# A change to a kernel

A Trainium2 kernel in Tile. Each change is traced through the code before it is run; then its result is given, and at the end why.

## The inputs

From the reference program:

~~~python
D_MODEL = 1024
BATCH = 1
SEQ = 1024
DEPTH = 1
CHUNK = 64
W_LRU = D_MODEL
LRU_HEADS = 16
LRU_HEAD_DIM = W_LRU // LRU_HEADS
CONV_WIDTH = 4
LRU_C = 8.0
W_POOL = D_MODEL
POOL_WINDOWS = (2, 4, 8, 16)
POOL_GROUPS = len(POOL_WINDOWS)
POOL_GROUP_DIM = W_POOL // POOL_GROUPS
LN_EPS = 1e-5
DEEPNORM_ALPHA = (2.0 * DEPTH) ** 0.25
DEEPNORM_BETA = (8.0 * DEPTH) ** -0.25
IN_WIDTH = 2 * W_LRU + 2 * W_POOL + 2 * D_MODEL
kernel_name = "hybrid_rglru_multiscale_pool_gated"
_drawn_inputs = setup_inputs
def setup_inputs(seed: int = 0) -> dict:
    key = jax.random.key(seed)
    ks = jax.random.split(key, 20)
    f32 = jnp.float32
    x = jax.random.normal(ks[0], (BATCH, SEQ, D_MODEL), f32)
    w_in = jax.random.normal(ks[1], (DEPTH, D_MODEL, IN_WIDTH), f32) * D_MODEL ** -0.5
    b_in = 0.01 * jax.random.normal(ks[2], (DEPTH, IN_WIDTH), f32)
    conv_w = jax.random.normal(ks[3], (DEPTH, CONV_WIDTH, W_LRU), f32) * CONV_WIDTH ** -0.5
    conv_b = 0.01 * jax.random.normal(ks[4], (DEPTH, W_LRU), f32)
    w_rgate = jax.random.normal(ks[5], (DEPTH, LRU_HEADS, LRU_HEAD_DIM, LRU_HEAD_DIM), f32) * LRU_HEAD_DIM ** -0.5
    b_rgate = 0.01 * jax.random.normal(ks[6], (DEPTH, W_LRU), f32)
    w_igate = jax.random.normal(ks[7], (DEPTH, LRU_HEADS, LRU_HEAD_DIM, LRU_HEAD_DIM), f32) * LRU_HEAD_DIM ** -0.5
    b_igate = 0.01 * jax.random.normal(ks[8], (DEPTH, W_LRU), f32)
    a_c = jax.random.uniform(ks[9], (DEPTH, W_LRU), f32, 0.9, 0.999)
    sig = a_c ** (1.0 / LRU_C)
    lru_lambda = jnp.log(sig) - jnp.log1p(-sig)
    w_pool = jax.random.normal(ks[10], (DEPTH, POOL_GROUPS, POOL_GROUP_DIM, POOL_GROUP_DIM), f32) * POOL_GROUP_DIM ** -0.5
    b_pool = 0.01 * jax.random.normal(ks[11], (DEPTH, W_POOL), f32)
    pool_scale = 1.0 + 0.1 * jax.random.normal(ks[12], (DEPTH, W_POOL), f32)
    w_proj_a = jax.random.normal(ks[13], (DEPTH, W_LRU, D_MODEL), f32) * (W_LRU ** -0.5 * DEEPNORM_BETA)
    w_proj_b = jax.random.normal(ks[14], (DEPTH, W_POOL, D_MODEL), f32) * (W_POOL ** -0.5 * DEEPNORM_BETA)
    w_out = jax.random.normal(ks[15], (DEPTH, D_MODEL, D_MODEL), f32) * (D_MODEL ** -0.5 * DEEPNORM_BETA)
    b_out = 0.01 * jax.random.normal(ks[16], (DEPTH, D_MODEL), f32)
    ln_gain = 1.0 + 0.02 * jax.random.normal(ks[17], (DEPTH, D_MODEL), f32)
    ln_bias = 0.02 * jax.random.normal(ks[18], (DEPTH, D_MODEL), f32)
    return {"x": x, "w_in": w_in, "b_in": b_in, "conv_w": conv_w, "conv_b": conv_b,
            "w_rgate": w_rgate, "b_rgate": b_rgate, "w_igate": w_igate, "b_igate": b_igate,
            "lru_lambda": lru_lambda, "w_pool": w_pool, "b_pool": b_pool, "pool_scale": pool_scale,
            "w_proj_a": w_proj_a, "w_proj_b": w_proj_b, "w_out": w_out, "b_out": b_out,
            "ln_gain": ln_gain, "ln_bias": ln_bias}
def setup_inputs(seed=0):
    import zlib
    import numpy as np
    out = dict(_drawn_inputs(seed))
    spreads = {}
    factors = {'b_in': 8.0,
     'conv_b': 8.0,
     'w_rgate': 2.686,
     'b_rgate': 200.0,
     'b_igate': 200.0,
     'b_pool': 8.0,
     'pool_scale': 6.966,
     'b_out': 6.838,
     'ln_gain': 23.812,
     'ln_bias': 24.028}
    for name, (base, spread) in spreads.items():
        noise = np.random.default_rng([zlib.crc32(name.encode()), seed]).standard_normal(out[name].shape)
        drawn = base * np.exp(spread * noise) if base else spread * noise
        out[name] = __import__('jax').numpy.asarray(drawn.astype(out[name].dtype))
    for name, factor in factors.items():
        out[name] = (out[name] * factor).astype(out[name].dtype)
    return out
~~~

## The kernel

This version passes the check below.

~~~python
from contextlib import ExitStack
import concourse.bass as bass
import concourse.tile as tile
from concourse import mybir
from concourse._compat import with_exitstack
F32 = mybir.dt.float32
F32R = mybir.dt.float32r
AF = mybir.ActivationFunctionType
ALU = mybir.AluOpType
P = 128
S = 1024
D = 1024
NK = D // P
H = 512
ALPHA = 2.0 ** 0.25
LRU_C = 8.0
EPS = 1e-5
WINDOWS = (2, 4, 8, 16)
PAD = 16
WARM = 8
NW = 14
NWORK = 10
FIRST = 100000
AHEAD = 500
C_BIN = 0
C_CONVB = 48
C_CONVW = 56
C_BR = 88
C_BI = 96
C_LAM = 104
C_BP = 112
C_PS = 120
NPC = 128
@with_exitstack
def layer_kernel(ctx: ExitStack, tc: tile.TileContext, xq, x, w_in, par, wg, w_pool, wpa, wpb, w_out, rows, out):
    nc = tc.nc
    def pool(name, bufs, space=None):
        kw = {} if space is None else {"space": space}
        return ctx.enter_context(tc.tile_pool(name=name, bufs=bufs, **kw))
    const = pool("const", 1)
    xpool = pool("xpool", 28)
    wpool = pool("wpool", NW)
    kpool = pool("kpool", NWORK)
    epool = pool("epool", 4)
    gpool = pool("gpool", 2)
    psum = pool("psum", 8, bass.MemoryType.PSUM)
    dram = pool("dram", 8, bass.MemoryType.DRAM)
    def xt(name, dt=F32R, shape=(P, 2, H)):
        return xpool.tile(list(shape), dt, tag="x", name=name)
    def wt(name, dt=F32R, shape=(P, 2, H)):
        return wpool.tile(list(shape), dt, tag="w", name=name)
    def kt(name, dt=F32, w=S):
        return kpool.tile([P, w], dt, tag="k", name=name)
    def et(name):
        return epool.tile([P, H], F32, tag="e", name=name)
    def bank(name):
        return psum.tile([P, H], F32, tag="ps", name=name)
    def spill(name):
        return dram.tile([P, S], F32, tag=name, name=name)
    ctx.enter_context(tc.manual_schedule(engines={mybir.EngineType.PE}))
    HALF = [slice(0, H), slice(H, S)]
    V, A = nc.vector, nc.scalar
    par_sb = const.tile([P, NPC], F32, name="par_sb")
    def pcol(base, c):
        return par_sb[:, base + c:base + c + 1]
    def split(raw, hi, lo):
        A.copy(hi, raw)
        V.tensor_tensor(lo, raw, hi.bitcast(F32), ALU.subtract)
    def passes(ps, w, m, first, last):
        (wh, wl), (mh, ml) = w, m
        for i, (a, b) in enumerate(((wh, mh), (wh, ml), (wl, mh))):
            nc.tensor.matmul(ps, a, b, start=first and i == 0, stop=last and i == 2, skip_group_check=True)
    KQ = 4
    class Weights:
        def __init__(self, name, w1, w2):
            self.name, self.out, self.tiles = name, {}, {}
            self.ra, self.rb = wt(f"ra_{name}", F32), wt(f"rb_{name}", F32)
            nc.sync.dma_start(self.ra, w1)
            nc.sync.dma_start(self.rb, w2)
        def pair(self, tag, js):
            hi, lo = self.tiles[tag] = wt(f"{tag}h_{self.name}"), wt(f"{tag}l_{self.name}")
            for i, j in enumerate(js):
                self.out[j] = (hi[:, i, :], lo[:, i, :])
            return hi, lo
        def split(self, tag, raw, js):
            split(raw, *self.pair(tag, js))
        def sums67(self):
            ra, rb = self.ra, self.rb
            self.p23, self.p14 = wt(f"p23_{self.name}", F32), wt(f"p14_{self.name}", F32)
            V.tensor_tensor(self.p14[:, 0, :], rb[:, 0, :], rb[:, 1, :], ALU.add)
            V.tensor_tensor(self.p23[:, 0, :], self.p14[:, 0, :], ra[:, 0, :], ALU.add)
            V.tensor_tensor(self.p23[:, 1, :], ra[:, 0, :], rb[:, 0, :], ALU.add)
        def sum53(self):
            V.tensor_tensor(self.p14[:, 1, :], self.p23[:, 0, :], self.ra[:, 1, :], ALU.add)
        def split4(self):
            hl = wt(f"wd_{self.name}")
            split(self.rb[:, 1, :], hl[:, 0, :], hl[:, 1, :])
            self.out[4] = (hl[:, 0, :], hl[:, 1, :])
        def step(self, js):
            if js == "12":
                self.split("wa", self.ra, (1, 2))
            elif js == "67":
                self.sums67()
                self.split("wb", self.p23, (6, 7))
            elif js == "53":
                self.sum53()
                self.split("wc", self.p14, (5, 3))
            else:
                self.split4()
    def product(ps, w, X, j, first, last):
        for q in range(KQ):
            sl = slice(q * P, (q + 1) * P)
            passes(ps, (w[j][0][:, sl], w[j][1][:, sl]), X[j][q], first and q == 0, last and q == KQ - 1)
    class Group:
        def __init__(self, name, w, X, *takes):
            self.name, self.w, self.X, self.takes = name, w, X, takes
        def mul(self, ps, j, first, last):
            product(ps, self.w, self.X, j, first, last)
        def copied(self, n, ps):
            t = et(f"{n}_{self.name}")
            with tc.high_priority(offset=FIRST):
                A.copy(t, ps)
            return t
        def take(self, i, *args):
            with tc.high_priority(offset=FIRST):
                self.takes[i](*args)
        def m1(self):
            self.a = bank(f"a_{self.name}")
            self.mul(self.a, 1, True, False)
            self.t1 = self.copied("m1", self.a)
        def m2(self):
            e = bank(f"e_{self.name}")
            self.mul(e, 2, True, True)
            self.take(0, e, self.t1)
        def m6(self):
            self.mul(self.a, 6, False, False)
            self.u2 = self.copied("u2", self.a)
        def m7(self):
            self.c = bank(f"c_{self.name}")
            self.mul(self.c, 7, True, False)
            self.t7 = self.copied("m7", self.c)
        def m5(self):
            self.mul(self.a, 5, False, False)
            self.take(3, self.a, self.t7)
        def m4(self):
            self.mul(self.c, 4, False, True)
            self.take(2, self.c, self.u2)
        def m3(self):
            self.mul(self.a, 3, False, True)
            self.take(1, self.a)
        def sums(self, between):
            self.m7()
            between()
            self.a = bank(f"a_{self.name}")
            self.mul(self.a, 6, True, False)
            self.u2 = self.copied("u2", self.a)
            self.m4()
            self.m5()
        def rest1(self):
            b = bank(f"b_{self.name}")
            self.mul(b, 1, True, True)
            self.t1 = self.copied("m1", b)
            with tc.high_priority(offset=FIRST):
                self.takes[4](self.t1)
        def rest3(self):
            self.mul(self.a, 3, False, True)
            self.take(1, self.a, self.t1)
    XA, ZA, XB, ZB, GA, GB = (8 * i for i in range(6))
    order = [("G", 0)]
    for c in range(6):
        order += [("A", c), ("G", c + 1)]
    order += [("A", 6), ("G", 7), ("A", 7)] + [("B", c) for c in range(NK)]
    def blocks_of(kind, c):
        if kind == "A":
            return XA + c, ZA + c
        if kind == "B":
            return XB + c, ZB + c
        sec = GA if c < 4 else GB
        return sec + c % 4, sec + c % 4 + 4
    def weights_steps(i):
        kind, c = order[i]
        n1, n2 = blocks_of(kind, c)
        return Weights(f"{kind}{c}", w_in[n1], w_in[n2])
    def load_group(i):
        with tc.high_priority(offset=AHEAD):
            w = weights_steps(i)
            for js in ("67", "53", "4", "12") if i >= len(order) - 2 else ("12", "67", "4", "53"):
                w.step(js)
        return w.out
    gw = {}
    def load_g(c):
        raw = gpool.tile([P, P], F32, tag="gr", name=f"gr{c}")
        hi = gpool.tile([P, P], F32R, tag="gh", name=f"gh{c}")
        lo = gpool.tile([P, P], F32R, tag="gl", name=f"gl{c}")
        nc.sync.dma_start(raw, wg[c])
        split(raw, hi, lo)
        gw[c] = hi, lo
    HEAD = [slice(0, 64), slice(64, 128)]
    LO, HI = HEAD
    sc_a = const.tile([P, 8], F32, name="sc_a")
    sc_t = const.tile([P, 8], F32, name="sc_t")
    def both(t, m1):
        for sl in HALF:
            V.tensor_tensor(t[:, sl], t[:, sl], m1, ALU.add)
    ya_d = [None] * NK
    def a_outputs(c):
        xp, zt = kt(f"xp{c}", w=S + 3), kt(f"z{c}")
        V.memset(xp[:, 0:3], 0.0)
        def c11(ps, m1):
            V.scalar_tensor_tensor(xp[:, 3:3 + H], ps, pcol(C_BIN + XA, c), m1, ALU.add, ALU.add)
        def c12(ps, rest=None):
            if rest is None:
                A.activation(xp[:, 3 + H:], ps, AF.Identity, bias=pcol(C_BIN + XA, c))
            else:
                V.scalar_tensor_tensor(xp[:, 3 + H:], ps, pcol(C_BIN + XA, c), rest, ALU.add, ALU.add)
        def c21(ps, u2):
            V.tensor_tensor(zt[:, HALF[0]], ps, u2, ALU.add)
        def c22(ps, m7):
            V.tensor_tensor(zt[:, HALF[1]], ps, m7, ALU.add)
        def c2(m1):
            both(zt, m1)
        return (xp, zt), (c11, c12, c21, c22, c2)
    def a_front(c, xp, zt):
        xc = kt(f"xc{c}")
        V.tensor_scalar(xc, xp[:, 0:S], pcol(C_CONVW, 4 * c), pcol(C_CONVB, c), ALU.mult, ALU.add)
        for j in range(1, 4):
            V.scalar_tensor_tensor(xc, xp[:, j:j + S], pcol(C_CONVW, 4 * c + j), xc, ALU.mult, ALU.add)
        xh, xl = kt(f"xch{c}", F32R), kt(f"xcl{c}", F32R)
        split(xc, xh, xl)
        A.activation(zt, zt, AF.Silu, bias=pcol(C_BIN + ZA, c), scale=-1.0)
        return xc, xh, xl
    def a_gates(c, xc, xh, xl, sz):
        gh, gl = gw[c]
        if c + 1 < NK:
            load_g(c + 1)
        r, i = kt(f"r{c}"), kt(f"i{c}")
        for h in range(2):
            pg = [bank(f"ps_g{c}_{h}_{n}") for n in range(2)]
            for k, (w, m) in enumerate(((gh, xh), (gh, xl), (gl, xh))):
                for n in range(2):
                    nc.tensor.matmul(pg[n], w[HEAD[n], :], m[HEAD[n], HALF[h]], start=k == 0, stop=k == 2)
            for t, half, ps, s, cb in ((r, LO, pg[0], LO, C_BR), (r, HI, pg[1], HI, C_BR),
                                       (i, LO, pg[0], HI, C_BI), (i, HI, pg[1], LO, C_BI)):
                A.activation(t[half, HALF[h]], ps[s], AF.Sigmoid, bias=par_sb[s, cb + c:cb + c + 1])
        a = kt(f"a{c}")
        A.activation(a, r, AF.Exp, scale=sc_a[:, c:c + 1])
        t = r
        A.activation(t, r, AF.Tanh, scale=sc_t[:, c:c + 1])
        V.tensor_tensor(i, i, xc, ALU.mult)
        V.scalar_tensor_tensor(i, a, 1.0, i, ALU.add, ALU.mult)
        V.scalar_tensor_tensor(a, a, 1.0, t, ALU.add, ALU.mult)
        V.tensor_scalar(a, a, -1.0, 1.0, ALU.mult, ALU.add)
        A.activation(t, t, AF.Sqrt)
        V.tensor_tensor(i, i, t, ALU.mult)
        hs = t
        V.tensor_tensor_scan(hs, a, i, 0.0, ALU.mult, ALU.add)
        V.tensor_tensor(hs, hs, sz, ALU.mult)
        ya_d[c] = spill(f"ya{c}")
        nc.sync.dma_start(ya_d[c], hs)
    sg_d = {}
    def g_outputs(sec, d):
        t = [kt(f"sg{sec}_{d + 4 * i}") for i in range(2)]
        def done(i, h, src, scale):
            A.activation(t[i][:, HALF[h]], src, AF.Sigmoid, bias=pcol(C_BIN + sec, d + 4 * i), scale=scale)
        def c11(ps, m1):
            V.tensor_tensor(t[0][:, HALF[0]], ps, m1, ALU.add)
        def c12(ps, rest=None):
            if rest is not None:
                V.tensor_tensor(rest, ps, rest, ALU.add)
                ps = rest
            done(0, 1, ps, 1.0)
        def c21(ps, u2):
            V.tensor_tensor(t[1][:, HALF[0]], ps, u2, ALU.add)
        def c22(ps, m7):
            V.tensor_tensor(t[1][:, HALF[1]], ps, m7, ALU.add)
        def store(i):
            sg_d[sec, d + 4 * i] = spill(f"sg{sec}_{d + 4 * i}")
            nc.sync.dma_start(sg_d[sec, d + 4 * i], t[i])
        def finish():
            done(0, 0, t[0][:, HALF[0]], 1.0)
            store(0)
            A.activation(t[1], t[1], AF.Sigmoid, bias=pcol(C_BIN + sec, d + 4), scale=-1.0)
            store(1)
        def plain(i, ps):
            for h in range(2):
                done(i, h, ps[h], 1.0)
            store(i)
        def c2(m1):
            both(t[1], m1)
        finish.plain = plain
        return finish, (c11, c12, c21, c22, c2)
    rcnt = const.tile([P, PAD], F32, name="rcnt")
    for t in range(PAD):
        nc.gpsimd.memset(rcnt[:, t:t + 1], 1.0 / (t + 1))
    yb_d = [None] * NK
    mixed = [None] * NK
    szb = [None] * NK
    def b_outputs(c):
        xp, zt = kt(f"xbp{c}", w=S + PAD), kt(f"zb{c}")
        V.memset(xp[:, 0:PAD], 0.0)
        def c11(ps, m1):
            V.scalar_tensor_tensor(xp[:, PAD:PAD + H], ps, pcol(C_BIN + XB, c), m1, ALU.add, ALU.add)
        def c12(ps, rest=None):
            if rest is None:
                A.activation(xp[:, PAD + H:], ps, AF.Identity, bias=pcol(C_BIN + XB, c))
            else:
                V.scalar_tensor_tensor(xp[:, PAD + H:], ps, pcol(C_BIN + XB, c), rest, ALU.add, ALU.add)
        def c21(ps, u2):
            V.tensor_tensor(zt[:, HALF[0]], ps, u2, ALU.add)
        def c22(ps, m7):
            V.tensor_tensor(zt[:, HALF[1]], ps, m7, ALU.add)
        def c2(m1):
            both(zt, m1)
        return (xp, zt), (c11, c12, c21, c22, c2)
    def b_front(c, xp, zt):
        win = WINDOWS[c // 2]
        cur, step, lo = xp, 1, 0
        n = 0
        while step < win:
            nxt = kt(f"sum{n}_{c}", w=S + PAD)
            lo += step
            V.tensor_tensor(nxt[:, lo:], cur[:, lo:], cur[:, lo - step:S + PAD - step], ALU.add)
            cur, step, n = nxt, step * 2, n + 1
        m = cur[:, PAD:]
        e = win - 1
        V.tensor_tensor(m[:, 0:e], m[:, 0:e], rcnt[:, 0:e], ALU.mult)
        V.tensor_tensor(m[:, 0:e], m[:, 0:e], xp[:, PAD:PAD + e], ALU.subtract)
        V.scalar_tensor_tensor(m[:, e:], m[:, e:], 1.0 / win, xp[:, PAD + e:], ALU.mult, ALU.subtract)
        mh, ml = kt(f"mixh{c}", F32R), kt(f"mixl{c}", F32R)
        split(m, mh, ml)
        mixed[c] = (mh, ml)
        A.activation(zt, zt, AF.Silu, bias=pcol(C_BIN + ZB, c), scale=-1.0)
        szb[c] = zt
    wp = {}
    def load_wp(g):
        raw = epool.tile([P, 2, 2 * P], F32, tag="e", name=f"wpr{g}")
        hl = wt(f"wp{g}")
        nc.sync.dma_start(raw, w_pool[g].rearrange("(k p) d -> p k d", p=P))
        r2 = raw.rearrange("p k d -> p (k d)")
        split(r2, hl[:, 0, :], hl[:, 1, :])
        wp[g] = hl
    def b_pool(g):
        hl = wp[g]
        for m in range(2):
            c = 2 * g + m
            y = szb[c]
            for h in range(2):
                ps = bank(f"ps_pool{c}_{h}")
                for k in range(2):
                    sl = slice(k * 2 * P + m * P, k * 2 * P + (m + 1) * P)
                    mh, ml = mixed[2 * g + k]
                    passes(ps, (hl[:, 0, sl], hl[:, 1, sl]), (mh[:, HALF[h]], ml[:, HALF[h]]), k == 0, k == 1)
                V.scalar_tensor_tensor(y[:, HALF[h]], ps, pcol(C_BP, c), y[:, HALF[h]], ALU.add, ALU.mult)
            A.mul(y, y, pcol(C_PS, c))
            yb_d[c] = spill(f"yb{c}")
            nc.sync.dma_start(yb_d[c], y)
    begin = ctx.enter_context(ExitStack())
    begin.enter_context(tc.manual_schedule(engines={mybir.EngineType.DVE, mybir.EngineType.Activation}))
    begin.enter_context(tc.high_priority(offset=FIRST))
    warm = kt("warm", F32R, H)
    V.memset(warm.bitcast(F32), 0.0)
    psw = bank("ps_warm")
    for i in range(WARM):
        nc.tensor.matmul(psw, warm[:, 0:P], warm, start=True, stop=True)
    first = blocks_of(*order[0])
    wr, wh, wl = [[f(f"{t}{n}") for n in range(2)] for t, f in
                  (("w0r", lambda n: wt(n, F32)), ("w0h", wt), ("w0l", wt))]
    xr = [[kt(f"xr{q}_{i}", F32) for i in range(2)] for q in range(KQ)]
    x13 = [[xt(f"x13{t}{q}") for t in "hl"] for q in range(KQ)]
    x2 = [xt(f"x2_{q}") for q in range(KQ)]
    xb = [xt(f"xb_{q}") for q in range(KQ)]
    def w0_part(t, n, a, b):
        return t[n].rearrange("p h (k m) -> p h k m", m=P)[:, :, a:b, :]
    def dma_w0(n, a, b):
        nc.sync.dma_start(w0_part(wr, n, a, b), w_in[first[n]].rearrange("p (h k) m -> p h k m", h=2)[:, :, a:b, :])
    def split_w0(n, a, b):
        split(*(w0_part(t, n, a, b) for t in (wr, wh, wl)))
    def dma_x(q, i, sl=slice(0, S)):
        nc.sync.dma_start(xr[q][i][:, sl], xq[q, i][:, sl])
    def quarter(q, kh, h):
        if kh == h:
            return x13[q][0][:, kh, :], x13[q][1][:, kh, :]
        t = x2[q] if kh else xb[q]
        return t[:, 0, :], t[:, 1, :]
    raws = {(0, 0): (0, 0), (1, 1): (0, 1), (0, 1): (1, 0), (1, 0): (1, 1)}
    def split_x(q, kh, h):
        i, p = raws[kh, h]
        split(xr[q][i][:, HALF[p]], *quarter(q, kh, h))
    ps0 = [[bank(f"ps_s{n}_{h}") for h in range(2)] for n in range(2)]
    def mm0(q, kh, h, n):
        sl = slice(q * P, (q + 1) * P)
        passes(ps0[n][h], (wh[n][:, kh, sl], wl[n][:, kh, sl]), quarter(q, kh, h),
               q == 0 and kh == h, q == KQ - 1 and kh != h)
    dma_w0(0, 0, 1)
    dma_x(0, 0, HALF[0])
    dma_w0(1, 0, 1)
    dma_x(0, 0, HALF[1])
    dma_x(0, 1, HALF[0])
    dma_x(0, 1, HALF[1])
    dma_w0(0, 1, KQ)
    dma_x(1, 0)
    dma_w0(1, 1, KQ)
    dma_x(1, 1)
    for q in range(2, KQ):
        dma_x(q, 0)
        dma_x(q, 1)
    nc.sync.dma_start(par_sb, par)
    X = {j: [None] * KQ for j in range(1, 8)}
    t13, t24 = [None] * KQ, [None] * KQ
    for q in range(KQ):
        X[1][q], X[2][q], X[3][q] = quarter(q, 0, 0), quarter(q, 1, 0), quarter(q, 1, 1)
    x57 = [[xt(f"x57{t}{q}") for t in "hl"] for q in range(KQ)]
    x64 = [[xt(f"x64{t}{q}") for t in "hl"] for q in range(KQ)]
    for q in range(KQ):
        for i, (a, b) in enumerate(((5, 6), (7, 4))):
            X[a][q] = (x57[q][0][:, i, :], x57[q][1][:, i, :])
            X[b][q] = (x64[q][0][:, i, :], x64[q][1][:, i, :])
    def hi(raw, t):
        A.copy(t, raw)
    def lo(raw, t, u):
        V.tensor_tensor(u, raw, t.bitcast(F32), ALU.subtract)
    def sum57(q):
        t13[q] = xt(f"t13_{q}", F32)
        r = xr[q][0].rearrange("p (i s) -> p i s", i=2)
        V.tensor_tensor(t13[q], r, xr[q][1][:, HALF[0]].unsqueeze(1).to_broadcast((P, 2, H)), ALU.subtract)
    def hi57(q):
        hi(t13[q], x57[q][0])
    def lo57(q):
        lo(t13[q], *x57[q])
    def sum6(q):
        t24[q] = wt(f"t24_{q}", F32)
        V.scalar_tensor_tensor(t24[q][:, 0, :], t13[q][:, 0, :], -1.0, xr[q][0][:, HALF[1]], ALU.mult, ALU.subtract)
    def sum4(q):
        V.scalar_tensor_tensor(t24[q][:, 1, :], t24[q][:, 0, :], -1.0, xr[q][1][:, HALF[1]], ALU.mult, ALU.subtract)
    def hi64(q, i):
        hi(t24[q][:, i, :], x64[q][0][:, i, :])
    def lo64(q, i):
        lo(t24[q][:, i, :], *(t[:, i, :] for t in x64[q]))
    def parts(q, between=None):
        r = xr[q][0].rearrange("p (i s) -> p i s", i=2)
        todo = [(r, *x13[q])] + [(xr[q][raws[p][0]][:, HALF[raws[p][1]]], *quarter(q, *p)) for p in ((0, 1), (1, 0))]
        if between is not None:
            split(*todo.pop(0))
            between()
        for raw, t, u in todo:
            hi(raw, t)
        for raw, t, u in todo:
            lo(raw, t, u)
        for kh, h in ((0, 0), (1, 1), (0, 1), (1, 0)):
            for n in range(2):
                mm0(q, kh, h, n)
    def each(f, qs, *a):
        for q in qs:
            f(q, *a)
    split_w0(0, 0, 1)
    for kh, h in ((0, 0), (1, 1), (0, 1), (1, 0)):
        split_x(0, kh, h)
        mm0(0, kh, h, 0)
        if kh == h == 0:
            split_w0(1, 0, 1)
        mm0(0, kh, h, 1)
    split_w0(0, 1, KQ)
    parts(1, lambda: split_w0(1, 1, KQ))
    w = weights_steps(1)
    lower, upper = (0, 1), (2, 3)
    each(sum57, lower)
    parts(2)
    each(hi57, lower)
    each(lo57, lower)
    parts(3)
    hi(w.ra, w.pair("wa", (1, 2))[0])
    each(sum57, upper)
    lo(w.ra, *w.tiles["wa"])
    w.sums67()
    w.sum53()
    each(hi57, upper)
    each(lo57, upper)
    w.split("wc", w.p14, (5, 3))
    w.split("wb", w.p23, (6, 7))
    each(sum6, lower)
    each(sum6, upper)
    outs = g_outputs(GA, 0)[0]
    tiles0, takes0 = a_outputs(0)
    g = Group("A0", w.out, X, *takes0)
    f5 = bank("f_A0")
    each(hi64, lower, 0)
    g.m1()
    g.m2()
    outs.plain(0, ps0[0])
    g.mul(f5, 5, True, False)
    t5 = g.copied("m5", f5)
    outs.plain(1, ps0[1])
    each(lo64, lower, 0)
    w.split4()
    g.m7()
    g.mul(f5, 3, False, True)
    each(hi64, upper, 0)
    each(lo64, upper, 0)
    V.tensor_tensor(t5, t5, g.t7, ALU.add)
    each(sum4, lower)
    each(hi64, lower, 1)
    each(lo64, lower, 1)
    each(sum4, upper)
    g.m6()
    each(hi64, upper, 1)
    each(lo64, upper, 1)
    g.take(1, f5, g.u2)
    g.take(3, g.a, t5)
    g.m4()
    begin.close()
    lam = par_sb[:, C_LAM:C_LAM + 8]
    sp = const.tile([P, 8], F32, name="sp")
    y = const.tile([P, 8], F32, name="sp_y")
    z = const.tile([P, 8], F32, name="sp_z")
    z2 = const.tile([P, 8], F32, name="sp_z2")
    acc = const.tile([P, 8], F32, name="sp_acc")
    nl = const.tile([P, 8], F32, name="sp_nl")
    nc.vector.tensor_scalar(nl, lam, -1.0, None, ALU.mult)
    nc.vector.tensor_tensor(y, lam, nl, ALU.min)
    nc.scalar.activation(y, y, AF.Exp)
    nc.vector.tensor_scalar(z, y, 2.0, None, ALU.add)
    nc.vector.reciprocal(z, z)
    nc.vector.tensor_tensor(z, z, y, ALU.mult)
    nc.vector.tensor_tensor(z2, z, z, ALU.mult)
    nc.vector.memset(acc, 2.0 / 19.0)
    for n in range(17, 0, -2):
        nc.vector.tensor_tensor(acc, acc, z2, ALU.mult)
        nc.vector.tensor_scalar(acc, acc, 2.0 / n, None, ALU.add)
    nc.vector.tensor_tensor(acc, acc, z, ALU.mult)
    nc.vector.scalar_tensor_tensor(sp, nl, 0.0, acc, ALU.max, ALU.add)
    nc.vector.tensor_scalar(sc_a, sp, -LRU_C, None, ALU.mult)
    nc.vector.tensor_scalar(sc_t, sp, 0.5 * LRU_C, None, ALU.mult)
    load_g(0)
    prev_m3 = prev_end = None
    due, last, ends, W = {}, [], [], {}
    for i in range(1, len(order)):
        kind, c = order[i]
        if i + 1 < len(order):
            W[i + 1] = load_group(i + 1)
        if kind == "B" and c % 2 == 1:
            load_wp(c // 2)
        if i == 1:
            tiles = tiles0
        elif kind == "A":
            tiles, takes = a_outputs(c)
        elif kind == "B":
            tiles, takes = b_outputs(c)
        else:
            finish, takes = g_outputs(GA if c < 4 else GB, c % 4)
        if i > 1:
            g = Group(f"{kind}{c}", W.pop(i), X, *takes)
        def between():
            for f in due.pop(i, []):
                f()
            if prev_m3:
                prev_m3()
            if prev_end:
                prev_end()
        if i == 1:
            prev_m3 = None
        elif i >= len(order) - 2:
            g.sums(between)
            prev_m3 = None
            last.append(g)
        else:
            g.m1()
            g.m7()
            between()
            g.m6()
            g.m2()
            g.m4()
            g.m5()
            if kind == "B" and order[i - 1][0] == "A":
                for f in due.pop(i + 1, []):
                    f()
            prev_m3 = g.m3
        if kind == "A":
            def prev_end(c=c, tiles=tiles, i=i):
                front = a_front(c, *tiles)
                due.setdefault(i + 2, []).append(lambda: a_gates(c, *front, tiles[1]))
        elif kind == "B":
            def prev_end(c=c, tiles=tiles, i=i):
                b_front(c, *tiles)
                if c % 2 == 1:
                    due.setdefault(i + 2, []).append(lambda: b_pool(c // 2))
        else:
            prev_end = finish
        if i >= len(order) - 2:
            ends.append(prev_end)
            prev_end = None
    def load_rows(name, src):
        raw, hi, lo = wt(f"wr_{name}", F32), wt(f"wh_{name}"), wt(f"wl_{name}")
        nc.sync.dma_start(raw, src)
        split(raw, hi, lo)
        return [(hi[:, k // KQ, (k % KQ) * P:(k % KQ + 1) * P], lo[:, k // KQ, (k % KQ) * P:(k % KQ + 1) * P])
                for k in range(NK)]
    def job(name, w, m):
        ps = [bank(f"ps_{name}_{h}") for h in range(2)]
        for k in range(NK):
            for a, b in ((w[k][0], m[k][0]), (w[k][0], m[k][1]), (w[k][1], m[k][0])):
                for h in range(2):
                    first = k == 0 and a is w[k][0] and b is m[k][0]
                    last = k == NK - 1 and a is w[k][1]
                    nc.tensor.matmul(ps[h], a, b[:, HALF[h]], start=first, stop=last)
        return ps
    def load_y(name, src):
        out = []
        for k in range(NK):
            raw = wt(f"{name}r{k}", F32, (P, S))
            nc.sync.dma_start(raw, src[k])
            hi, lo = xt(f"{name}h{k}", F32R, (P, S)), xt(f"{name}l{k}", F32R, (P, S))
            split(raw, hi, lo)
            out.append((hi, lo))
        return out
    names = [f"pa{d}" for d in range(NK)] + [f"pb{d}" for d in range(NK)]
    PW = {}
    def ahead(i):
        if i < len(names) and i not in PW:
            PW[i] = load_rows(names[i], (wpa if i < NK else wpb)[i % NK])
    ahead(0)
    with tc.high_priority(offset=AHEAD):
        ya = load_y("ya", ya_d)
    for f in ("rest1", "m2", "rest3"):
        for g in last:
            getattr(g, f)()
    for f in ends:
        f()
    ahead(1)
    mA = [None] * NK
    for d in range(NK):
        ahead(d + 2)
        mA[d] = xt(f"mA{d}", F32, (P, S))
        nc.sync.dma_start(mA[d], sg_d[GA, d])
        ps = job(f"pa{d}", PW.pop(d), ya)
        if d == 2:
            b_pool(3)
        for h in range(2):
            V.tensor_tensor(mA[d][:, HALF[h]], ps[h], mA[d][:, HALF[h]], ALU.mult)
    yb = load_y("yb", yb_d)
    mh, ml = [None] * NK, [None] * NK
    for d in range(NK):
        ahead(NK + d + 2)
        m = wt(f"m{d}", F32, (P, S))
        nc.sync.dma_start(m, sg_d[GB, d])
        ps = job(f"pb{d}", PW.pop(NK + d), yb)
        mh[d], ml[d] = xt(f"mh{d}", F32R, (P, S)), kt(f"ml{d}", F32R)
        for h in range(2):
            sl = HALF[h]
            V.tensor_tensor(m[:, sl], ps[h], m[:, sl], ALU.mult)
            V.tensor_tensor(m[:, sl], m[:, sl], mA[d][:, sl], ALU.add)
            split(m[:, sl], mh[d][:, sl], ml[d][:, sl])
    wo = {}
    for e in range(2):
        for k in range(NK):
            raw = et(f"wor{e}_{k}")
            nc.sync.dma_start(raw, w_out[k * P:(k + 1) * P, e * H:(e + 1) * H])
            hl = wt(f"wo{e}_{k}") if e == 0 else xt(f"wo{e}_{k}")
            split(raw, hl[:, 0, :], hl[:, 1, :])
            wo[e, k] = (hl[:, 0, :], hl[:, 1, :])
    rb = []
    for i in range(3):
        t = xt(f"row{i}", F32, (P, S))
        nc.sync.dma_start(t, rows[i:i + 1, :].to_broadcast((P, D)))
        rb.append(t)
    b_row, g_row, be_row = rb
    zt, stats = [], []
    for s in range(NK):
        t = xt(f"z{s}", F32, (P, S))
        nc.sync.dma_start(t, x[s * P:(s + 1) * P, :])
        V.scalar_tensor_tensor(t, t, ALPHA, b_row, ALU.mult, ALU.add)
        zt.append(t)
        stats.append(const.tile([P, 4 if s == NK - 1 else 2, 6], F32, name=f"stats{s}"))
    eps = const.tile([P, 1], F32, name="eps")
    nc.gpsimd.memset(eps, EPS)
    def o_mm(ps, s, e, ks, sl=slice(0, H)):
        for k in ks:
            wh, wl = (w[:, sl] for w in wo[e, k])
            a, b = mh[k][:, s * P:(s + 1) * P], ml[k][:, s * P:(s + 1) * P]
            for i, (l, r) in enumerate(((a, wh), (a, wl), (b, wh))):
                nc.tensor.matmul(ps, l, r, start=(k == 0 and i == 0), stop=(k == NK - 1 and i == 2))
    def o_evac(ps, s, lo, hi):
        w = D // stats[s].shape[1]
        nc.vector.tensor_tensor(zt[s][:, lo:hi], ps, zt[s][:, lo:hi], ALU.add)
        for c in range(lo, hi, w):
            nc.vector.bn_stats(stats[s][:, c // w, :], zt[s][:, c:c + w])
    def o_norm(s):
        mv = const.tile([P, 2], F32, name=f"mv{s}")
        sd = const.tile([P, 1], F32, name=f"sd{s}")
        nc.vector.bn_aggr(mv, stats[s])
        nc.scalar.activation(sd, mv[:, 1:2], AF.Sqrt, bias=eps)
        sls = [slice(e * H, (e + 1) * H) for e in range(2)]
        for sl in sls:
            nc.vector.scalar_tensor_tensor(zt[s][:, sl], zt[s][:, sl], mv[:, 0:1], g_row[:, sl], ALU.subtract, ALU.mult)
        nc.vector.reciprocal(sd, sd)
        for sl in sls:
            nc.vector.scalar_tensor_tensor(zt[s][:, sl], zt[s][:, sl], sd, be_row[:, sl], ALU.mult, ALU.add)
            nc.sync.dma_start(out[s * P:(s + 1) * P, sl], zt[s][:, sl])
    pre = []
    for s in range(3):
        ps = bank(f"ps_o{s}_0")
        o_mm(ps, s, 0, range(NK - 1))
        pre.append(ps)
    for s in range(NK):
        if s < 3:
            ps = pre[s]
            o_mm(ps, s, 0, [NK - 1])
        else:
            ps = bank(f"ps_o{s}_0")
            o_mm(ps, s, 0, range(NK))
        o_evac(ps, s, 0, H)
    for s in range(NK - 1):
        ps = bank(f"ps_o{s}_1")
        o_mm(ps, s, 1, range(NK))
        o_evac(ps, s, H, D)
        o_norm(s)
    s = NK - 1
    for w in (slice(0, H // 2), slice(H // 2, H)):
        ps = bank(f"ps_o{s}_1_{w.start}")[:, 0:H // 2]
        o_mm(ps, s, 1, range(NK), w)
        o_evac(ps, s, H + w.start, H + w.stop)
    o_norm(s)
def kernel(x, w_in, b_in, conv_w, conv_b, w_rgate, b_rgate, w_igate, b_igate, lru_lambda, w_pool, b_pool,
           pool_scale, w_proj_a, w_proj_b, w_out, b_out, ln_gain, ln_bias):
    import numpy as np
    import concourse.bacc as bacc
    from concourse.bass_utils import run_bass_kernel_spmd
    f = np.float32
    x2 = np.asarray(x)[0]
    def blocks(w):
        w = np.asarray(w)
        return np.ascontiguousarray(w.reshape(NK, P, -1, P).transpose(2, 1, 0, 3))
    def cols(v):
        return np.asarray(v).reshape(-1, P).T
    par = np.zeros((P, NPC), f)
    par[:, C_BIN:C_BIN + 48] = cols(b_in[0])
    par[:, C_CONVB:C_CONVB + 8] = cols(conv_b[0])
    par[:, C_CONVW:C_CONVW + 32] = np.asarray(conv_w[0]).reshape(4, NK, P).transpose(2, 1, 0).reshape(P, 32)
    par[:, C_BR:C_BR + 8] = cols(b_rgate[0])
    par[:, C_BI:C_BI + 8] = np.roll(cols(b_igate[0]), 64, axis=0)
    par[:, C_LAM:C_LAM + 8] = cols(lru_lambda[0])
    par[:, C_BP:C_BP + 8] = cols(b_pool[0])
    par[:, C_PS:C_PS + 8] = cols(pool_scale[0])
    wr, wi = (np.asarray(w[0]).reshape(NK, 2, 64, 64) for w in (w_rgate, w_igate))
    wg = np.ascontiguousarray(np.concatenate(
        [np.concatenate([wr[:, 0], wi[:, 0]], axis=2), np.concatenate([wi[:, 1], wr[:, 1]], axis=2)], axis=1))
    rows = np.stack([np.asarray(b_out[0]), np.asarray(ln_gain[0]), np.asarray(ln_bias[0])])
    xt = x2.T.reshape(2, 4, P, 2, H)
    xq = np.stack([np.stack([xt[0, :, :, 0], xt[1, :, :, 1]], axis=2), np.stack([xt[0, :, :, 1], xt[1, :, :, 0]], axis=2)], axis=1)
    arrays = {
        "xq": np.ascontiguousarray(xq).reshape(4, 2, P, S),
        "x": np.ascontiguousarray(x2),
        "w_in": blocks(w_in[0]),
        "par": par,
        "wg": wg,
        "w_pool": np.ascontiguousarray(w_pool[0]),
        "wpa": blocks(w_proj_a[0]),
        "wpb": blocks(w_proj_b[0]),
        "w_out": np.ascontiguousarray(w_out[0]),
        "rows": rows,
    }
    nc = bacc.Bacc("TRN2", target_bir_lowering=False, num_devices=1, dynamic_dma_scratch_size=2048)
    args = [nc.dram_tensor(f"in_{n}", a.shape, mybir.dt.from_np(a.dtype), kind="ExternalInput").ap()
            for n, a in arrays.items()]
    o = nc.dram_tensor("out_0", (S, D), F32, kind="ExternalOutput")
    with tile.TileContext(nc) as tc:
        layer_kernel(tc, *args, o.ap())
    r = run_bass_kernel_spmd(nc, [{f"in_{n}": a for n, a in arrays.items()}], core_ids=[0])
    return r.results[0]["out_0"].reshape(1, S, D)
~~~

## The check

Each version is built for the chip and then run in the instruction-level simulator with its race detector on. The run must end, and the outputs must be finite and agree with the reference within bounds. A version can fail by a data race, a semaphore race, a deadlock, NaN or inf, wrong values, a read of memory that it has not written, or a refusal by the build. The simulator fills memory that was never written with NaN and refuses most reads of bytes that still belong to an earlier tile. Tile gives a tile its slot at its first write; tiles of one tag take their slots in the order in which the code first writes them, while other ready work may be reordered; a deadlock over slots is found when the kernel is built.

## Change 1, to the kernel above

~~~diff
--- before.py
+++ after.py
@@ -202,7 +202,13 @@
     def both(t, m1):
         for sl in HALF:
             V.tensor_tensor(t[:, sl], t[:, sl], m1, ALU.add)
-    ya_d = [None] * NK
+    y_d = {n: (dram.tile([NK, P, S], F32, tag=f"y{n}", name=f"y{n}"),
+               dram.tile([NK, P, S], F32, tag=f"ny{n}", name=f"ny{n}")) for n in "ab"}
+    def store_y(n, c, y):
+        ny = kt(f"ny{n}{c}")
+        A.mul(ny, y, -1.0)
+        for t, src in zip(y_d[n], (y, ny)):
+            nc.sync.dma_start(t[c], src)
     def a_outputs(c):
         xp, zt = kt(f"xp{c}", w=S + 3), kt(f"z{c}")
         V.memset(xp[:, 0:3], 0.0)
@@ -255,8 +261,7 @@
         hs = t
         V.tensor_tensor_scan(hs, a, i, 0.0, ALU.mult, ALU.add)
         V.tensor_tensor(hs, hs, sz, ALU.mult)
-        ya_d[c] = spill(f"ya{c}")
-        nc.sync.dma_start(ya_d[c], hs)
+        store_y("a", c, hs)
     sg_d = {}
     def g_outputs(sec, d):
         t = [kt(f"sg{sec}_{d + 4 * i}") for i in range(2)]
@@ -292,7 +297,6 @@
     rcnt = const.tile([P, PAD], F32, name="rcnt")
     for t in range(PAD):
         nc.gpsimd.memset(rcnt[:, t:t + 1], 1.0 / (t + 1))
-    yb_d = [None] * NK
     mixed = [None] * NK
     szb = [None] * NK
     def b_outputs(c):
@@ -352,8 +356,7 @@
                     passes(ps, (hl[:, 0, sl], hl[:, 1, sl]), (mh[:, HALF[h]], ml[:, HALF[h]]), k == 0, k == 1)
                 V.scalar_tensor_tensor(y[:, HALF[h]], ps, pcol(C_BP, c), y[:, HALF[h]], ALU.add, ALU.mult)
             A.mul(y, y, pcol(C_PS, c))
-            yb_d[c] = spill(f"yb{c}")
-            nc.sync.dma_start(yb_d[c], y)
+            store_y("b", c, y)
     begin = ctx.enter_context(ExitStack())
     begin.enter_context(tc.manual_schedule(engines={mybir.EngineType.DVE, mybir.EngineType.Activation}))
     begin.enter_context(tc.high_priority(offset=FIRST))
@@ -588,67 +591,115 @@
         if i >= len(order) - 2:
             ends.append(prev_end)
             prev_end = None
-    def load_rows(name, src):
-        raw, hi, lo = wt(f"wr_{name}", F32), wt(f"wh_{name}"), wt(f"wl_{name}")
-        nc.sync.dma_start(raw, src)
-        split(raw, hi, lo)
-        return [(hi[:, k // KQ, (k % KQ) * P:(k % KQ + 1) * P], lo[:, k // KQ, (k % KQ) * P:(k % KQ + 1) * P])
-                for k in range(NK)]
-    def job(name, w, m):
-        ps = [bank(f"ps_{name}_{h}") for h in range(2)]
-        for k in range(NK):
-            for a, b in ((w[k][0], m[k][0]), (w[k][0], m[k][1]), (w[k][1], m[k][0])):
-                for h in range(2):
-                    first = k == 0 and a is w[k][0] and b is m[k][0]
-                    last = k == NK - 1 and a is w[k][1]
-                    nc.tensor.matmul(ps[h], a, b[:, HALF[h]], start=first, stop=last)
-        return ps
-    def load_y(name, src):
+    def summed(name, terms):
+        t = dram.tile([KQ, P, H], F32, tag=name, name=name)
+        nc.gpsimd.dma_start(t, terms[0])
+        for u in terms[1:]:
+            nc.gpsimd.dma_start(t, u, accum_op=ALU.add, max_dma_last_dim=2048)
+        return t
+    def weight_sums(n, w):
+        a11, a12, a21, a22 = (w[KQ * i:KQ * i + KQ, :, KQ * k:KQ * k + KQ, :].rearrange("n p k m -> n p (k m)")
+                              for i in range(2) for k in range(2))
+        p1 = summed(f"p1{n}", (a21, a22))
+        p2 = summed(f"p2{n}", (a11, p1))
+        return {1: a11, 2: a12, 4: a22, 5: p1, 6: p2, 7: summed(f"p3{n}", (a11, a21)), 3: summed(f"p4{n}", (a12, p2))}
+    def input_sums(n):
+        (b11, b12, b21, b22), (n11, n12, n21, n22) = (
+            [t[KQ * k:KQ * k + KQ, :, HALF[h]] for k in range(2) for h in range(2)] for t in y_d[n])
+        t1 = summed(f"t1{n}", (b11, n12))
+        return {1: b11, 2: b21, 3: b22, 5: t1, 6: summed(f"t2{n}", (b12, n11, n22)), 7: summed(f"t3{n}", (b22, n12)),
+                4: summed(f"t4{n}", (t1, b22, n21))}
+    ORDER = (1, 2, 6, 7, 5, 4, 3)
+    steps = [(n, j) for n in "ab" for j in ORDER]
+    src, ops = {}, {}
+    def operand(name, d):
         out = []
-        for k in range(NK):
-            raw = wt(f"{name}r{k}", F32, (P, S))
-            nc.sync.dma_start(raw, src[k])
-            hi, lo = xt(f"{name}h{k}", F32R, (P, S)), xt(f"{name}l{k}", F32R, (P, S))
+        for i in range(2):
+            raw, hi, lo = wt(f"{name}r{i}", F32), xt(f"{name}h{i}"), xt(f"{name}l{i}")
+            nc.sync.dma_start(raw, d[2 * i:2 * i + 2].rearrange("g p c -> p g c"))
             split(raw, hi, lo)
-            out.append((hi, lo))
+            out += [(hi[:, k, :], lo[:, k, :]) for k in range(2)]
         return out
-    names = [f"pa{d}" for d in range(NK)] + [f"pb{d}" for d in range(NK)]
-    PW = {}
     def ahead(i):
-        if i < len(names) and i not in PW:
-            PW[i] = load_rows(names[i], (wpa if i < NK else wpb)[i % NK])
+        if i < len(steps) and i not in ops:
+            n, j = steps[i]
+            with tc.high_priority(offset=AHEAD):
+                ops[i] = [operand(f"{t}{n}{j}", src[t, n][j]) for t in "xw"]
+    for n, w in (("a", wpa), ("b", wpb)):
+        src["w", n] = weight_sums(n, w)
+    src["x", "a"] = input_sums("a")
     ahead(0)
-    with tc.high_priority(offset=AHEAD):
-        ya = load_y("ya", ya_d)
     for f in ("rest1", "m2", "rest3"):
         for g in last:
             getattr(g, f)()
     for f in ends:
         f()
-    ahead(1)
     mA = [None] * NK
-    for d in range(NK):
-        ahead(d + 2)
-        mA[d] = xt(f"mA{d}", F32, (P, S))
-        nc.sync.dma_start(mA[d], sg_d[GA, d])
-        ps = job(f"pa{d}", PW.pop(d), ya)
-        if d == 2:
-            b_pool(3)
-        for h in range(2):
-            V.tensor_tensor(mA[d][:, HALF[h]], ps[h], mA[d][:, HALF[h]], ALU.mult)
-    yb = load_y("yb", yb_d)
     mh, ml = [None] * NK, [None] * NK
-    for d in range(NK):
-        ahead(NK + d + 2)
-        m = wt(f"m{d}", F32, (P, S))
-        nc.sync.dma_start(m, sg_d[GB, d])
-        ps = job(f"pb{d}", PW.pop(NK + d), yb)
-        mh[d], ml[d] = xt(f"mh{d}", F32R, (P, S)), kt(f"ml{d}", F32R)
-        for h in range(2):
-            sl = HALF[h]
-            V.tensor_tensor(m[:, sl], ps[h], m[:, sl], ALU.mult)
-            V.tensor_tensor(m[:, sl], m[:, sl], mA[d][:, sl], ALU.add)
-            split(m[:, sl], mh[d][:, sl], ml[d][:, sl])
+    def load_sg(sec, d):
+        t = xt(f"sgl{sec}_{d}", F32, (P, S)) if d < KQ else kt(f"sgl{sec}_{d}")
+        nc.sync.dma_start(t, sg_d[sec, d])
+        return t
+    def split_m(d, scale):
+        mh[d], ml[d] = xt(f"mh{d}", F32R, (P, S)), kt(f"ml{d}", F32R) if d < KQ else wt(f"ml{d}", F32R, (P, S))
+        A.mul(mh[d], mA[d], scale)
+        V.scalar_tensor_tensor(ml[d], mA[d], scale, mh[d].bitcast(F32), ALU.mult, ALU.subtract)
+    for n, sec in (("a", GA), ("b", GB)):
+        a, c, m1, um = [[None] * KQ for _ in range(4)]
+        sg = {}
+        def into(d, h, t):
+            if n == "b":
+                V.tensor_tensor(mA[d][:, HALF[h]], mA[d][:, HALF[h]], t, ALU.add)
+        def place(d, h, t):
+            return mA[d][:, HALF[h]] if n == "a" else t
+        for j in ORDER:
+            i = steps.index((n, j))
+            if (n, j) == ("a", 6):
+                b_pool(3)
+            if (n, j) == ("a", 7):
+                src["x", "b"] = input_sums("b")
+            ahead(i + 1)
+            X_, W_ = ops.pop(i)
+            for g in range(KQ):
+                if j == 1:
+                    a[g] = bank(f"pa_{n}{g}")
+                elif j == 7:
+                    c[g] = bank(f"pc_{n}{g}")
+                ps = a[g] if j in (1, 6, 5, 3) else c[g] if j != 2 else bank(f"pe_{n}{g}")
+                for q in range(KQ):
+                    sl = slice(q * P, (q + 1) * P)
+                    passes(ps, (W_[g][0][:, sl], W_[g][1][:, sl]), X_[q],
+                           j in (1, 2, 7) and q == 0, j in (2, 4, 3) and q == KQ - 1)
+                d1, d2 = g, g + KQ
+                with tc.high_priority(offset=FIRST):
+                    if j == 1:
+                        m1[g] = et(f"m1_{n}{g}")
+                        A.copy(m1[g], ps)
+                    elif j == 6:
+                        um[g] = kt(f"um_{n}{g}")
+                        A.copy(um[g][:, HALF[0]], ps)
+                    elif j == 7:
+                        A.copy(um[g][:, HALF[1]], ps)
+                if j in (2, 5, 4):
+                    d, h = {2: (d1, 0), 5: (d2, 1), 4: (d2, 0)}[j]
+                    t = m1[g] if j == 2 else um[g][:, HALF[h]]
+                    if j in (2, 5):
+                        if n == "a":
+                            mA[d] = xt(f"mA{d}", F32, (P, S))
+                        sg[d] = load_sg(sec, d)
+                    with tc.high_priority(offset=FIRST):
+                        V.tensor_tensor(t, ps, t, ALU.add)
+                    V.tensor_tensor(place(d, h, t), t, sg[d][:, HALF[h]], ALU.mult)
+                    into(d, h, t)
+                    if n == "b" and j == 4:
+                        split_m(d2, -1.0)
+                elif j == 3:
+                    t = et(f"c12_{n}{g}") if n == "b" else None
+                    with tc.high_priority(offset=FIRST):
+                        V.tensor_tensor(place(d1, 1, t), ps, sg[d1][:, HALF[1]], ALU.mult)
+                    into(d1, 1, t)
+                    if n == "b":
+                        split_m(d1, 1.0)
     wo = {}
     for e in range(2):
         for k in range(NK):
~~~

### Trace

1. Hunks in order.
 - `store_y` and `y_d`: four DRAM tiles `[NK, P, S]`, one extra `k` tile `ny…`, two stores.
 - `a_gates`: `store_y("a", c, hs)` replaces the spill.
 - `yb_d` is dropped, and `b_pool` calls `store_y("b", c, y)`.
 - Projections: `load_rows`, `job` and `load_y` are removed. Added are DRAM sums by accumulating gpsimd DMAs, `operand`, seven products per projection, and new uses of tags `x`, `w`, `k`, `e`, `ps`.

2. Does anything read `y_d` before it is written? A7 is order index 15. Its front runs in `between` at 16 and sets `due[17]`, which the B-after-A branch pops in that same trip, so `a_gates(7)` precedes `input_sums("a")`. For "b", B5 is index 21 and its `b_pool(2)` is due at 23, popped in `between`. `b_pool(3)` is called at `("a", 6)`. `ORDER = (1, 2, 6, 7, 5, 4, 3)` puts that before `input_sums("b")` at 7, and `ends` has set `mixed[6..7]` and `szb`. All eight rows of `y` and `ny` are written first.

3. Tag `k`, 10 slots: can `ny` starve? In a middle A trip the live tiles before `ny` are `xp{c+1}`, two `sg` of the previous G, `xc`, `xh`, `xl`, `z{c}`, `r`, `i`, `a`: 10. `ny` reads `hs`. By then `a`, `i` and `xc` are finished, and the gate matmuls are earlier in PE order, so a slot returns without `ny`. In a B trip: four mix tiles, two `zb`, `xbp2`, `zb2`, `xbp3` make 9, and `ny` is the tenth. The second `ny` can follow the first one's store or the release of `zb`. At `("a", 6)`: four mix tiles, two `zb`, two `ny`, then `um0` and `um1`. `um2` follows the pool matmuls, which precede it on PE. Later, four `um` and four `sgl` make 8. At the last product `ml[0..3]` follow finished `um` and `sgl` tiles.

4. The algebra. Stored weights give p1=a21+a22, p2=a11+p1, p3=a11+a21, p4=a12+p2. Negating the second output row turns Winograd's S1 and S2 into −p1 and −p2, S3 into p3 and S4 into p4. The inputs must then be b11−b12 for 5, b12−b11−b22 for 6, b22−b12 for 7, and b11−b12+b22−b21 for 4. The lines give `(b11, n12)`, `(b12, n11, n22)`, `(b22, n12)`, `(t1, b22, n21)`: a match.
 Bank `a` holds M1, then M1+M6, then +M5, then +M3; bank `c` holds M7, then M7+M4. So c11=M1+M2, c22=`a` after 5 plus M7, c21=`c`+(M1+M6), c12=`a` after 3. Row two is negative, and `split_m(d2, -1.0)` restores it after both projections have been summed with that sign. The sg values themselves already carry the true sign, by `scale=-1.0` in `finish`.

5. Indices. `blocks` gives `[n, p, k, m]`; a slice merged to `n p (k m)` is `[4, 128, 512]`, with m contiguous and k stepping 128, so the merge is legal. `operand` pairs two blocks into `[128, 2, 512]`: `W_[g]` is output block g, with columns `q*128` for contraction block q, and `X_[q]` is contraction block q. In each d2 block, half 1 is written at 5 and half 0 at 4 before the split; in d1, half 0 at 2 and half 1 at 3.

6. PSUM banks, 8: `a[0..3]` from product 1 through 3, `pe` at 2 and the pool banks at 6 in the other four, then `c[0..3]` from 7 through 4. The starts are at 1, 2 and 7 only, each in its own bank, so no `first_mm` clears another open sum. The Trainium skill's PSUM page allows a synchronised read in the middle of a group, which the copies after 1, 6 and 7 are; Tile supplies the waits against the next PE write.

7. Tag `x`, 28 slots. Before the last groups the X tiles are 8+4+8+8=28. `sums` of B6 and B7 finishes products 7, 6, 4 and 5, releasing the 16 tiles of `x57` and `x64`; `ahead(0)` takes 8. In the loop, two operand sets are 16, eight `mA` are 8, four `sgl` are 4: 28.
 Does `mh[4]` in "b" at product 4 then need a 29th? Yes, at g=0. The weight tiles for g=0,1 are released after g=1's matmuls. Those need only `ops` for 4 and bank `c[1]`, already in place. The set for 3 is earlier in code order than `mh[4]`, so its slots are given first. Once `mh[4]` is placed, `mA[4]` is freed too. No cycle.

8. Tag `w`, 14: B6 and B7 still hold four tiles each and `wp3` one, so 5 remain for four raws that are released after splitting. Later `ml[4..7]` and eight `wo0` tiles make 12. Tag `e`, 4: two `t1` of the last groups end before all four `m1` must be live; the `m1` end at product 2. `c12` and `wor` tiles cycle.

9. The accumulating DMAs. The Trainium skill's DMA page says accumulation is gpsimd-only, which `nc.gpsimd.dma_start(t, u, accum_op=ALU.add, …)` meets, and warns that an accumulate's destination must not be touched until the earlier DMA has completed. Here each one writes the same DRAM tile `t` as the preceding DMA, and Tile tracks that write-after-write and the later reads of `t` with semaphores. No destination element repeats within one DMA.

10. Are descriptors a limit? The program sets `dynamic_dma_scratch_size=2048`, and these are the first gpsimd DMAs. One accumulating DMA has 4×128 rows of 2048 bytes, or up to 512 runs each side, at 16 bytes up to 8 KiB of write descriptors. The page places each ring over 16 partitions, so 2048 bytes per partition would be 32 KiB. A single DMA fits that total; how it is divided by engine is not printed, nor is the exact meaning of `max_dma_last_dim`. Rows of 512 elements are under the 2048-element compute limit on that page.

11. New engine operands: `A.mul(ny, y, -1.0)` is SBUF to SBUF; the `tensor_tensor` calls take at most one PSUM input; `split_m` rounds into F32R and subtracts its fp32 view, as `split` does. No gpsimd compute touches PSUM. The extra fp32 sums add rounding of the order already met in the first matrix product.

12. Weighing: no certain fault emerged. The riskiest new access is the chained accumulation into `t` followed by `operand`'s sync load of it, closed by Tile's tracking of that one tile. Remaining doubt lies in the builder's handling of the gpsimd DMAs with small scratch, and in the exactly full `x` tag. The forecast is a pass.

Verdict before the run: it passes the check (chance of passing: 74 in 100).

### Result

The version passed the check.

## Why change 1 passed

A near version deadlocked:

~~~text
DeadlockException: Deadlock detected!
Tile wo0_6_5375 (needed by I-5376, InstTensorCopy from kernel.py::67) is waiting for a slot of tag 'w' of pool 'wpool' (bufs=14); all of that tag's slots are held by ml0_5283, ml1_5302, ml2_5321, ml3_5340, ml4_5207, ml5_5226, ml6_5245, ml7_5264, wo0_0_5345, wo0_1_5350, wo0_2_5355, wo0_3_5360, wo0_4_5365, wo0_5_5370.
If the tiles on a line above must be live at the same time, raise bufs= for their tag or give some of them another tag.
  line 816, in kernel: with tile.TileContext(nc) as tc:
~~~

From that version to this one:

~~~diff
--- before.py
+++ after.py
@@ -638,9 +638,9 @@
     mh, ml = [None] * NK, [None] * NK
     def load_sg(sec, d):
-        t = kt(f"sgl{sec}_{d}")
+        t = xt(f"sgl{sec}_{d}", F32, (P, S)) if d < KQ else kt(f"sgl{sec}_{d}")
         nc.sync.dma_start(t, sg_d[sec, d])
         return t
     def split_m(d, scale):
-        mh[d], ml[d] = xt(f"mh{d}", F32R, (P, S)), wt(f"ml{d}", F32R, (P, S))
+        mh[d], ml[d] = xt(f"mh{d}", F32R, (P, S)), kt(f"ml{d}", F32R) if d < KQ else wt(f"ml{d}", F32R, (P, S))
         A.mul(mh[d], mA[d], scale)
         V.scalar_tensor_tensor(ml[d], mA[d], scale, mh[d].bitcast(F32), ALU.mult, ALU.subtract)
~~~

The place most likely to break is tag `w` at the handover to the output projection. `o_mm` reads every `ml[k]`, and its last reads come with `e` = 1 and `s` = 7, so no `ml` slot is released before then. The eight `wo0_k` tiles take `w` slots too.

In the near version `split_m` put all eight `ml` in `w`, so 8 + 8 = 16 tiles had to be live in 14 slots. The message lists exactly `ml0` to `ml7` and `wo0_0` to `wo0_5`, with `wo0_6` waiting. The first `o_mm` covers `range(NK - 1)`, so it needs `wo0_6`, and nothing can release a slot.

The line `kt(f"ml{d}", F32R) if d < KQ else wt(...)` leaves 4 + 8 = 12 in `w`. The four moved tiles are written at product 3, after product 4 has finished with the `um` tiles and the upper `sgl` tiles, so `k` has room.

`load_sg` now puts four `sgl` tiles in `x`. Two operand sets, eight `mA` and four `sgl` make 16 + 8 + 4 = 28, exactly full. At the end eight `mh`, eight `wo1`, three rows and eight `z` make 27.

The rule of slots per tag comes from the code and the message.

The trace in hindsight. Step 8 decided it: "`ml[4..7]` and eight `wo0` tiles make 12" against 14, with step 3 covering `ml[0..3]` in `k` and step 7 the 28 of `x`. Step 7 stops before the output projection's 27 in `x`, which fits. Step 10 rests on a guess about how the descriptor ring is divided and on the unprinted meaning of `max_dma_last_dim`; the pass settles that the build and simulator accept these DMAs, not how a chip runs them. The pass also settles the doubt over the full `x` tag. Step 12 ranked the chained accumulation as riskiest, while the near version's run shows slot supply as the place that broke.

To carry over. When a change moves long-lived tiles between tags, add up for each tag every tile that the next phase must hold together before its first release, and compare the sum with `bufs`.
